# A change to a kernel

A Trainium2 kernel in raw Bass. Each change is traced through the code before it is run; then its result is given, and at the end why.

## The inputs

From the reference program:

~~~python
D_MODEL = 1024
BATCH = 1
SEQ = 512
DEPTH = 2
CHUNK = 128
A_GROUPS = 4
A_GROUP_DIM = 128
A_WIDTH = A_GROUPS * A_GROUP_DIM
DIL_WINDOWS = (128, 512, 2048)
DIL_RATES = (1, 4, 16)
N_DIL = 3
B_HEADS = 8
B_HEAD_DIM = 64
B_WIDTH = B_HEADS * B_HEAD_DIM
ROPE_DIM = B_HEAD_DIM // 4
ROPE_THETA = 500000.0
C_WIDTH = 512
C_KERNEL = 31
D_WIDTH = 512
D_KERNEL = 3
D_FF = -(-8 * D_MODEL // (3 * 256)) * 256
EPS = 1e-6
NEG_INF = -1e30
AB_IN = 2 * A_WIDTH + 3 * N_DIL * B_HEADS * B_HEAD_DIM
AB_OUT = A_WIDTH + B_WIDTH
CD_IN = 2 * C_WIDTH + 3 * D_WIDTH
CD_OUT = C_WIDTH + D_WIDTH
N_AB = (DEPTH + 1) // 2
N_CD = DEPTH // 2
kernel_name = 'hybrid_gmlp_dilattn_conformer_shortconv'
_drawn_inputs = setup_inputs
def setup_inputs(seed: int = 0) -> dict:
    key = jax.random.key(seed)
    ks = jax.random.split(key, 24)
    f32 = jnp.float32
    def nrm(k, shape, scale):
        return jax.random.normal(k, shape, f32) * scale
    def gain(k, shape):
        return 1.0 + 0.05 * jax.random.normal(k, shape, f32)
    return {
        'x': jax.random.normal(ks[0], (BATCH, SEQ, D_MODEL), f32),
        'ab_norm_g': gain(ks[1], (N_AB, D_MODEL)),
        'ab_w_in': nrm(ks[2], (N_AB, D_MODEL, AB_IN), D_MODEL ** -0.5),
        'sgu_norm_g': gain(ks[3], (N_AB, A_WIDTH)),
        'sgu_norm_b': nrm(ks[4], (N_AB, A_WIDTH), 0.02),
        'sgu_w': nrm(ks[5], (N_AB, A_GROUPS, CHUNK, CHUNK), 0.5 * CHUNK ** -0.5),
        'sgu_bias': gain(ks[6], (N_AB, A_GROUPS, CHUNK)),
        'q_norm_g': gain(ks[7], (N_AB, N_DIL, B_HEAD_DIM)),
        'k_norm_g': gain(ks[8], (N_AB, N_DIL, B_HEAD_DIM)),
        'ab_w_out': nrm(ks[9], (N_AB, AB_OUT, D_MODEL), AB_OUT ** -0.5),
        'cd_norm_g': gain(ks[10], (N_CD, D_MODEL)),
        'cd_w_in': nrm(ks[11], (N_CD, D_MODEL, CD_IN), D_MODEL ** -0.5),
        'conv_c_w': nrm(ks[12], (N_CD, C_KERNEL, C_WIDTH), C_KERNEL ** -0.5),
        'conv_c_b': nrm(ks[13], (N_CD, C_WIDTH), 0.02),
        'c_ln_g': gain(ks[14], (N_CD, C_WIDTH)),
        'c_ln_b': nrm(ks[15], (N_CD, C_WIDTH), 0.02),
        'conv_d_w': nrm(ks[16], (N_CD, D_KERNEL, D_WIDTH), D_KERNEL ** -0.5),
        'cd_w_out': nrm(ks[17], (N_CD, CD_OUT, D_MODEL), CD_OUT ** -0.5),
        'ffn_norm_g': gain(ks[18], (DEPTH, D_MODEL)),
        'ffn_w_gate': nrm(ks[19], (DEPTH, D_MODEL, D_FF), D_MODEL ** -0.5),
        'ffn_w_up': nrm(ks[20], (DEPTH, D_MODEL, D_FF), D_MODEL ** -0.5),
        'ffn_w_down': nrm(ks[21], (DEPTH, D_FF, D_MODEL), D_FF ** -0.5),
    }
def setup_inputs(seed=0):
    import zlib
    import numpy as np
    out = dict(_drawn_inputs(seed))
    spreads = {}
    factors = {'sgu_norm_g': 5.646,
     'sgu_norm_b': 26.966,
     'q_norm_g': 8.0,
     'k_norm_g': 8.0,
     'conv_c_b': 4.637,
     'c_ln_g': 3.362,
     'c_ln_b': 8.0,
     'sgu_bias': 3.072}
    for name, (base, spread) in spreads.items():
        noise = np.random.default_rng([zlib.crc32(name.encode()), seed]).standard_normal(out[name].shape)
        drawn = base * np.exp(spread * noise) if base else spread * noise
        out[name] = __import__('jax').numpy.asarray(drawn.astype(out[name].dtype))
    for name, factor in factors.items():
        out[name] = (out[name] * factor).astype(out[name].dtype)
    return out
~~~

## The kernel

This version passes the check below. Parts that the changes do not touch are left out, as marked.

~~~python
from contextlib import ExitStack
import concourse.bass as bass
from concourse import mybir
F32 = mybir.dt.float32
F32R = mybir.dt.float32r
I32 = mybir.dt.int32
ALU = mybir.AluOpType
ACT = mybir.ActivationFunctionType
P = 128
T = 512
D = 1024
KD = D // P
FF = 2816
NF = FF // P
TB = T // P
HALF = NF // 2
PAIRS = 4
NB_SLOTS = 9
A_SLOTS = 8
AB_SLOTS = A_SLOTS + NB_SLOTS * PAIRS + NB_SLOTS
GU_SLOTS = 2 * NF
DN_SLOTS = 2 * KD
CD_SLOTS = 20
CDO_SLOTS = 8
C_TAPS = 31
D_TAPS = 3
KEYS = T + 2 * P
EPS = 1e-6
# ... lines 29 to 31 left out
S_FFN0 = AB_SLOTS
S_DN0 = S_FFN0 + GU_SLOTS
S_CD = S_DN0 + DN_SLOTS
S_FFN1 = S_CD + CD_SLOTS + CDO_SLOTS
S_DN1 = S_FFN1 + GU_SLOTS
V_QK = 0
V_AB, V_F0, V_CD, V_F1 = 6, 14, 22, 30
V_CW = 38
V_CB = V_CW + 4 * C_TAPS
V_LG = V_CB + 4
V_LB = V_LG + 4
V_DW = V_LB + 4
V_N = V_DW + 4 * D_TAPS
C_ID = 0
# ... lines 46 to 50 left out
MISC = 2
SC = 3
PT = 5
OB = 7
STAT, BC = 7, 6
def build(nc, x_cls, x_nat, w_ab, w_dn0, w_cd, w_dn1, vecs_d, consts_d, rows_d, sguw_d, masks_d, rope_d, out):
    with ExitStack() as ctx:
        def alloc(c, name, shape, dt=F32):
            return c.enter_context(nc.sbuf_tensor(name, shape, dt))
        def sem(name):
            return ctx.enter_context(nc.semaphore(name))
        xres = alloc(ctx, "xres", [P, KD, T])
        xg_hi = alloc(ctx, "xg_hi", [P, KD, T], F32R)
        xg_lo = alloc(ctx, "xg_lo", [P, KD, T], F32R)
# ... lines 65 to 67 left out
        sq_acc = alloc(ctx, "sq_acc", [P, T])
        sq_buf = alloc(ctx, "sq_buf", [P, 2, T])
        tmp = alloc(ctx, "tmp", [P, 2, T])
        vecs = alloc(ctx, "vecs", [P, V_N])
# ... lines 72 to 82 left out
        ident = consts[:, C_ID:C_ID + P]
        with ExitStack() as ab:
# ... lines 85 to 91 left out
            with ExitStack() as a:
                vg = alloc(a, "vg", [P, 4, T])
# ... lines 94 to 104 left out
        with ExitStack() as ffn:
            h_hi = alloc(ffn, "h_hi", [P, NF, T], F32R)
            h_lo = alloc(ffn, "h_lo", [P, NF, T], F32R)
            g_act = alloc(ffn, "g_act", [P, 2, T])
        with ExitStack() as cd:
            ccat_hi = alloc(cd, "ccat_hi", [P, KD, T], F32R)
            ccat_lo = alloc(cd, "ccat_lo", [P, KD, T], F32R)
            c_in = alloc(cd, "c_in", [P, 4, T])
            c_acc = alloc(cd, "c_acc", [P, 4, T])
            c_gate = alloc(cd, "c_gate", [P, 2, T])
            c_sig = alloc(cd, "c_sig", [P, 2, T])
# ... lines 116 to 126 stand in the diff
        dve = sem("dve")
        xh_ready, xg_ready, sq_ready, sq_used = sem("xh_ready"), sem("xg_ready"), sem("sq_ready"), sem("sq_used")
        stat_ready, rstd_tok, bc_ready, rstd_ready = (
            sem(n) for n in ("stat_ready", "rstd_tok", "bc_ready", "rstd_ready"))
        a_lin, gelu_done, sguw_masked, vt_ready, ln_ready, mix_ready, cat_f, cat_h, cat_l = (
            sem(n) for n in ("a_lin", "gelu_done", "sguw_masked", "vt_ready", "ln_ready", "mix_ready",
                             "cat_f", "cat_h", "cat_l"))
        qkv_used, qk_cur_ready = sem("qkv_used"), sem("qk_cur_ready")
        scores_ready, scores_used, exp_done, probs_ready, pt_ready, pt_out, pv_done = (
            sem(n) for n in ("scores_ready", "scores_used", "exp_done", "probs_ready", "pt_ready", "pt_out",
                             "pv_done"))
        misc_ready, misc_used, rq_ready = sem("misc_ready"), sem("misc_used"), sem("rq_ready")
        out_ready, out_used = sem("out_ready"), sem("out_used")
        up_used, lin_ready, silu_done, h_f, h_h, h_ready, dn_used = (
# ... lines 141 to 146 stand in the diff
            return raw[:, (s % 3) * KD * P:(s % 3 + 1) * KD * P]
        def raw_late(q, tiles):
            return raw[:, (q % 4) * HALF * P:((q % 4) * HALF + tiles) * P]
        def hi_lo_ab(s):
            o = (s % 3) * 16 * P
            return split[:, o:o + KD * P], split[:, o + KD * P:o + 2 * KD * P]
        def hi_lo_late(q, tiles):
            o = (q % 2) * 22 * P
            return split[:, o:o + tiles * P], split[:, o + tiles * P:o + 2 * tiles * P]
# ... lines 156 to 161 left out
        def _(sp):
            def load(dst, src, s_):
                sp.dma_start(dst, src).then_inc(s_, 16)
# ... lines 165 to 177 stand in the diff
            with sp.Fori(1, 6) as i:
                for b in range(3):
                    sp.wait_ge(lo_ready, 3 * i + (b - 2))
                    slot(w_ab, 3 * i + b, raw_ab(b), raw3[b])
            sp.wait_ge(xg_ready, KD)
            sp.wait_ge(sq_used, KD)
# ... lines 184 to 211 left out
        def _(pool):
# ... lines 213 to 215 left out
            def lo_part(s, src, hi_lo):
                hi, lo = hi_lo
                pool.wait_ge(hi_ready, s + 1)
                pool.tensor_tensor(lo, src, hi.bitcast(F32), ALU.subtract).then_inc(lo_ready, 1)
            with pool.Fori(0, 17) as i:
                for b in range(3):
# ... lines 222 to 254 stand in the diff
                if s >= 3:
                    act.wait_ge(slot_done, s - 2)
                act.activation(hi_lo_ab(s)[0], raw_ab(s), ACT.Copy).then_inc(hi_ready, 1)
                act.wait_ge(a_lin, j + 1)
                dst = vg[:, j, :] if j < 4 else u[:, j - 4, :]
                act.activation(natural(dst), classes(tmp[:, j % 2, :]), ACT.Gelu).then_inc(gelu_done, 1)
# ... lines 261 to 274 left out
            def pair_stage(st, attn, proj=True):
                for j in range(NB_SLOTS):
# ... lines 277 to 280 left out
                    if attn and j < 8:
                        attention_softmax(j, n)
                    if not (isinstance(st, int) and s + 2 >= AB_SLOTS):
                        act.wait_ge(raw3[(j + 1) % 3], 16 * (3 * st + (S_PAIR + j + 2) // 3 + 1))
# ... lines 285 to 291 stand in the diff
                        bank = MISC if j == 8 else j % 2
                        if j < 6:
                            if attn:
                                act.wait_ge(qk_cur_ready, 6 * st)
                            act.activation(qk_next[:, j, :], ps[:, bank, :], ACT.Copy)
                            if j >= 2:
                                act.wait_ge(misc_ready, misc_ssq(st, j // 2 - 1, attn))
# ... lines 299 to 303 left out
                        else:
                            if j == 6 and attn:
                                act.wait_ge(misc_ready, misc_base(st, attn) + 3)
                            act.activation(v_raw[:, j - 6, :], ps[:, bank, :], ACT.Copy).then_inc(qkv_used, 1)
                if attn:
                    concat_hi(st + 3, 4 + st, tmp[:, 0, :])
            pair_stage(0, False)
# ... lines 311 to 342 stand in the diff
                                act.activation(dst, g_act[:, 1, :], ACT.Copy).then_inc(h_h, 1)
                n = GU_SLOTS // 4
# ... lines 345 to 368 stand in the diff
                    n_cat += 1
                if q == 21:
                    for i in range(4):
                        act.wait_ge(xc_ready, i + 1)
                        act.wait_ge(sq_used, 3 * KD + i - 1)
                        act.activation(sq_buf[:, i % 2, :], c_acc[:, i, :], ACT.Square).then_inc(sq_ready, 1)
                if q == 22:
                    for i in range(4):
                        act.wait_ge(cn_ready, i + 1)
                        act.activation(c_in[:, i, :], c_acc[:, i, :], ACT.Silu, scale=vecs[:, V_LG + i:V_LG + i + 1],
                                       bias=vecs[:, V_LB + i:V_LB + i + 1]).then_inc(csilu_done, 1)
# ... lines 380 to 394 stand in the diff
        def _(pe):
            def passes(out_, hi, lo, t, m_hi, m_lo, first, last):
                w_hi, w_lo = hi[:, t * P:(t + 1) * P], lo[:, t * P:(t + 1) * P]
                pe.matmul(out_, w_hi, m_hi, start=first, stop=False)
                pe.matmul(out_, w_hi, m_lo, start=False, stop=False)
                return pe.matmul(out_, w_lo, m_hi, start=False, stop=last)
            def project(s, hi_lo, bank, act_hi, act_lo, kts=range(KD), ready=None):
                pe.wait_ge(lo_ready, s + 1)
                for t, k in enumerate(kts):
                    if ready is not None:
                        pe.wait_ge(ready[0], ready[1] + k + 1)
                    last = passes(ps[:, bank, :], *hi_lo, t, act_hi[:, k, :], act_lo[:, k, :], t == 0,
                                  t == len(kts) - 1)
                last.then_inc(slot_done, 1)
            def norm_sums(which, mean_col):
                pe.wait_ge(sq_used, (8, 16, 24, 28, 36)[which - 1])
                for r in range(TB):
                    last = pe.matmul(ps[:, STAT, r:r + 1], sq_acc[:, r * P:(r + 1) * P],
                                     consts[:, mean_col:mean_col + 1], start=True, stop=True)
                last.then_inc(stat_ready, 1)
            def norm_spread(which):
                pe.wait_ge(rstd_tok, which)
                for r in range(TB):
                    last = pe.transpose(ps[:, BC, r * P:(r + 1) * P],
                                        rstd_t[:, r:r + 1].to_broadcast([P, P]), ident)
                last.then_inc(bc_ready, 1)
# ... lines 421 to 432 stand in the diff
                rows_ = slice(64 * h, 64 * h + 64)
                cls = slice(r * P, (r + 1) * P)
                if j:
# ... lines 436 to 440 left out
            def turn(n):
                pe.wait_ge(probs_ready, n + 1)
                for c in range(KEYS // P):
                    last = pe.transpose(probsT[:, c * P:(c + 1) * P], prob[:, c * P:(c + 1) * P], ident)
                last.then_inc(pt_ready, 1)
            def weigh(j, n):
# ... lines 447 to 449 left out
                for c, (g, blk) in enumerate(blocks):
                    last = pe.matmul(ps[64 * h:64 * h + 64, OB, r * P:(r + 1) * P],
# ... lines 452 to 472 left out
            def head_spread(b, t, k, st):
                misc_done_before(k)
                pe.wait_ge(rq_ready, 3 * st + b + 1)
                for r in range(TB):
                    c = (t * TB + r) * 2
                    last = pe.transpose(ps[:, MISC, r * P:(r + 1) * P],
                                        wide[:, c * 64:(c + 2) * 64], ident)
                last.then_inc(misc_ready, 1)
            def pair_stage(st, attn, proj=True):
                base = misc_base(st, attn)
                nv = 3 if attn else 0
                for j in range(NB_SLOTS):
# ... lines 485 to 495 left out
                    if attn and j == 1:
                        turn_v(2, st, base + 2)
                    if proj:
                        if j in (2, 4, 6):
                            head_sums(j // 2 - 1, base + nv + 3 * (j // 2 - 1), st)
# ... lines 501 to 513 stand in the diff
                            pe.wait_ge(qkv_used, 9 * st + j - 1)
# ... lines 515 to 521 stand in the diff
                            pe.wait_ge(qkv_used, 9 * st)
                        else:
# ... lines 524 to 535 stand in the diff
                            for c in range(TB):
                                last = pe.matmul(ps[:, SC + g, c * P:(c + 1) * P], vg[:, c, g * P:(g + 1) * P],
                                                 sguw[:, g, :], start=True, stop=True)
                            last.then_inc(mix_ready, 1)
                    if attn and j >= 1:
# ... lines 541 to 552 left out
            for n in range(KD):
                pe.wait_ge(out_used, max(KD, 6 + n))
                last = passes(ps[:, n % 3, :], hi, lo, n, cat_hi[:, KD - 1, :], cat_lo[:, KD - 1, :], True, True)
                last.then_inc(out_ready if n < KD - 1 else slot_done, 1)
            def gate_up(s0, q0, f0, which):
                def body(i, first):
                    for b in range(4):
                        if not first:
                            pe.wait_ge(up_used if b % 2 else lin_ready, 2 * i + (f0 + b // 2 - 1))
                        elif b == 0:
# ... lines 563 to 569 stand in the diff
                    body(i, False)
            xg_base = {2: KD, 3: 2 * KD, 4: 3 * KD}
            norm_index = {2: 2, 3: 3, 4: 5}
            def down(s1, f0, n0):
                def body(i, first):
                    for b in range(4):
                        bank = 4 + b // 2
# ... lines 577 to 588 stand in the diff
                body(0, True)
                with pe.Fori(1, DN_SLOTS // 4) as i:
                    body(i, False)
            gate_up(S_FFN0, 0, 0, 2)
            down(S_DN0, 0, 0)
            e = 0
            pe.wait_ge(dn_used, KD)
            for q in range(CD_SLOTS):
                if e >= 6:
# ... lines 598 to 604 stand in the diff
                q = CD_SLOTS + m
                hi, lo = hi_lo_late(q, KD)
                pe.wait_ge(lo_ready, S_CD + q + 1)
                for n in range(2):
                    pe.wait_ge(cd_used, e - 5)
                    for t in range(4):
                        last = passes(ps[:, e % 6, :], hi, lo, 4 * n + t, ccat_hi[:, 4 * half + t, :],
                                      ccat_lo[:, 4 * half + t, :], t == 0, t == 3)
                    if n == 0:
                        last.then_inc(cdo_ready, 1)
# ... lines 615 to 621 stand in the diff
                last.then_inc(mean_ready, 1)
            pe.wait_ge(ccat_l, 4)
            out_slot(0, 1)
# ... lines 625 to 636 left out
        def _(v):
            order = [0, 0]
            def link(ins, fence=True):
                order[1] += 1
                ins.then_inc(dve, 1)
                if fence:
                    v.wait_ge(dve, order[0] + order[1])
            def gate():
                link(v.memset(gate_cell[:], 0.0), fence=False)
            def rsqrt(n):
                m, y, t, h = (z[:, 0:n] for z in (st_m, st_y, st_t, st_h))
                link(v.tensor_scalar(t.bitcast(I32), m.bitcast(I32), 1, None, ALU.logical_shift_right), fence=False)
                link(v.tensor_scalar(h, m, -0.5, None, ALU.mult))
                link(v.tensor_scalar(y.bitcast(I32), t.bitcast(I32), -1.0, MAGIC, ALU.mult, ALU.add))
                for _ in range(3):
# ... lines 652 to 663 stand in the diff
                rsqrt(TB)
                v.tensor_copy(rstd_t[:], st_y[:, 0:TB]).then_inc(rstd_tok, 1)
                if spread:
                    v.wait_ge(bc_ready, which)
# ... lines 668 to 694 stand in the diff
                gate()
                v.tensor_tensor_reduce(out=sm[:], in0=scores, in1=masks[:, j % TB, :], scale=-0.125, scalar=BIG,
                                       op0=ALU.add, op1=ALU.min, accum_out=nmax[:, j % 2:j % 2 + 1])\
# ... lines 698 to 706 left out
            def head_factors(b, k):
# ... lines 708 to 710 left out
                for t in range(2):
                    ins = v.tensor_tensor(m4[:, t, :, :],
# ... lines 713 to 715 left out
                ins = v.tensor_scalar(st_m[:, 0:16], st_m[:, 0:16], EPS, None, ALU.add)
# ... lines 717 to 753 left out
            def pair_stage(st, attn, proj=True):
                base = misc_base(st, attn)
                nv = 3 if attn else 0
                for j in range(NB_SLOTS):
# ... lines 758 to 773 left out
                    if proj and j in (3, 5, 7):
                        rotate((j - 3) // 2)
                    if attn and j == 0:
                        v_out(1, base + 1)
# ... lines 778 to 784 stand in the diff
                        if j == 0:
                            v.wait_ge(xnat_loaded, 16)
                        v.tensor_tensor(xres[:, j, :], xres[:, j, :], ps[:, j % 2, :], ALU.add).then_inc(out_used, 1)
                if proj:
# ... lines 789 to 810 left out
            def gmlp_gate():
                for g in range(4):
# ... lines 813 to 816 left out
                    bias = rows[:, 2, g * P:(g + 1) * P].unsqueeze(1).to_broadcast([P, TB, P])
# ... lines 818 to 831 left out
            with v.Fori(1, PAIRS) as st:
                order[0], order[1] = (st - 1) * per + start, 0
                pair_stage(st, True)
                assert order[1] == per, order[1]
            order[0], order[1] = 0, start + 3 * per
            pair_stage(PAIRS, True, proj=False)
# ... lines 838 to 844 stand in the diff
                        f = 2 * i + (f0 + h)
                        v.wait_ge(slot_done, 4 * i + (s0 + 2 * h + 1))
                        scaled(tmp[:, 0, :], 2 * h).then_inc(lin_ready, 1)
                        v.wait_ge(slot_done, 4 * i + (s0 + 2 * h + 2))
                        scaled(tmp[:, 1, :], 2 * h + 1).then_inc(up_used, 1)
                        v.wait_ge(up_used, f + 1)
                        v.wait_ge(silu_done, f + 1)
                        v.tensor_tensor(g_act[:, 1, :], g_act[:, 0, :], tmp[:, 1, :], ALU.mult).then_inc(h_f, 1)
# ... lines 853 to 892 stand in the diff
                scaled(tmp[:, i % 2, :], (2 * i) % 6).then_inc(cd_used, 1)
                v.wait_ge(slot_done, S_CD + 2 * i + 2)
                if i >= 2:
# ... lines 896 to 902 stand in the diff
                v.wait_ge(slot_done, S_CD + b + 1)
                scaled(tmp[:, 0, :], b % 6).then_inc(cd_used, 1)
                conv_steps(CONV_STEP, 4)
                v.wait_ge(slot_done, S_CD + b + 2)
                scaled(tmp[:, 1, :], (b + 1) % 6).then_inc(cd_used, 1)
                v.wait_ge(cd_used, b + 2)
# ... lines 909 to 925 left out
            def add_out(m):
                nonlocal e
                for n in range(2):
                    if n == 0:
                        v.wait_ge(cdo_ready, m + 1)
                    else:
                        v.wait_ge(slot_done, S_CD + CD_SLOTS + m + 1)
# ... lines 933 to 945 stand in the diff
            v.wait_ge(bc_ready, 4)
            for i in range(4):
                v.tensor_tensor(c_acc[:, i, :], c_acc[:, i, :], ps[:, BC, :], ALU.mult).then_inc(cn_ready, 1)
            for i in range(4):
# ... lines 950 to 960 stand in the diff
CONV_EARLY = 10
CONV_STEP = 6
def misc_base(st, attn):
    return 9 + 12 * (st - 1) if attn else 0
# ... lines 965 to 969 left out
def kernel(**inputs):
# ... lines 971 to 977 left out
    def slot(w, c, ks=k8):
        return _tiles(w, [c] * len(ks), ks)
# ... lines 980 to 996 left out
    def down(layer):
        w = a["ffn_w_down"][layer]
        return np.stack([slot(w, 128 * n, list(range(HALF * h, HALF * h + HALF))) for n in range(8) for h in range(2)])
    w_ab = np.stack(slots + gate_up(0))
# ... lines 1001 to 1012 left out
    x_cls = np.ascontiguousarray(x.reshape(128, KD, 128, 4).transpose(0, 1, 3, 2).reshape(128, KD, T))
# ... lines 1014 to 1021 left out
    vecs = np.concatenate(qk + [cols(a["ab_norm_g"][0]), cols(a["ffn_norm_g"][0]), cols(a["cd_norm_g"][0]),
                                cols(a["ffn_norm_g"][1]), taps(a["conv_c_w"][0]), cols(a["conv_c_b"][0]),
                                cols(a["c_ln_g"][0]), cols(a["c_ln_b"][0]), taps(a["conv_d_w"][0])], axis=1)
# ... lines 1025 to 1056 left out
    for name in arrays:
        arrays[name] = np.ascontiguousarray(arrays[name])
        args.append(nc.dram_tensor(name, arrays[name].shape, _mybir.dt.float32, kind="ExternalInput").ap())
# ... lines 1060 to 1064 left out
~~~

## The check

Each version is built for the chip and then run in the instruction-level simulator with its race detector on. The run must end, and the outputs must be finite and agree with the reference within bounds. A version can fail by a data race, a semaphore race, a deadlock, NaN or inf, wrong values, a read of memory that it has not written, or a refusal by the build. The simulator fills memory that was never written with NaN and refuses most reads of bytes that still belong to an earlier tile.

## Change 1, to the kernel above

~~~diff
--- before.py
+++ after.py
@@ -116,11 +116,13 @@
             d_y = alloc(cd, "d_y", [P, 2, T])
             d_z = alloc(cd, "d_z", [P, 2, T])
             d_out = alloc(cd, "d_out", [P, 2, T])
+            prods = alloc(cd, "prods", [P, 3, T])
         ps = ctx.enter_context(nc.psum_tensor("ps", [P, 8, T], F32))
         scores = ps[:, SC:SC + 2, :].rearrange("p b t -> p (b t)")[:, 0:KEYS]
         probsT = ps[:, PT:PT + 2, :].rearrange("p b t -> p (b t)")[:, 0:KEYS]
-        x_loaded, xnat_loaded, const_loaded, a_loaded, rope_loaded, masks_loaded = (
-            sem(n) for n in ("x_loaded", "xnat_loaded", "const_loaded", "a_loaded", "rope_loaded", "masks_loaded"))
+        x_loaded = [sem(f"x_loaded_{k}") for k in range(KD)]
+        vecs_loaded, xnat_loaded, const_loaded, a_loaded, rope_loaded, masks_loaded = (
+            sem(n) for n in ("vecs_loaded", "xnat_loaded", "const_loaded", "a_loaded", "rope_loaded", "masks_loaded"))
         raw3 = [sem(f"raw3_{i}") for i in range(3)]
         raw4 = [sem(f"raw4_{i}") for i in range(4)]
         hi_ready, lo_ready, slot_done = sem("hi_ready"), sem("lo_ready"), sem("slot_done")
@@ -141,6 +143,7 @@
             sem(n) for n in ("up_used", "lin_ready", "silu_done", "h_f", "h_h", "h_ready", "dn_used"))
         cd_used, cgate_act, ccat_f, ccat_h, ccat_l, conv, mean_ready, xc_ready = (
             sem(n) for n in ("cd_used", "cgate_act", "ccat_f", "ccat_h", "ccat_l", "conv", "mean_ready", "xc_ready"))
+        c_ready, prod_ready, prod_added = sem("c_ready"), sem("prod_ready"), sem("prod_added")
         cn_ready, csilu_done, cdo_ready, stored = (
             sem(n) for n in ("cn_ready", "csilu_done", "cdo_ready", "stored"))
         def raw_ab(s):
@@ -165,13 +168,14 @@
             def slot(dram, index, dst, s_):
                 load(dst, dram[index, :, :] if isinstance(index, int) else
                      dram[bass.ds(index, 1), :, :].rearrange("a p n -> p (a n)"), s_)
-            load(vecs[:], vecs_d, const_loaded)
             slot(w_ab, 0, raw_ab(0), raw3[0])
+            load(vecs[:], vecs_d, vecs_loaded)
             for k in range(KD):
-                load(xres[:, k, :], x_cls[:, k, :], x_loaded)
+                load(xres[:, k, :], x_cls[:, k, :], x_loaded[k])
+                if k in (3, 7):
+                    s = k // 4 + 1
+                    slot(w_ab, s, raw_ab(s), raw3[s])
             load(consts[:], consts_d, const_loaded)
-            for s in (1, 2):
-                slot(w_ab, s, raw_ab(s), raw3[s])
             load(sguw[:], sguw_d, a_loaded)
             load(rows[:], rows_d, a_loaded)
             load(rope[:], rope_d, rope_loaded)
@@ -222,33 +226,51 @@
                     lo_part(3 * i + b, raw_ab(b), hi_lo_ab(b))
             for s in (51, 52):
                 lo_part(s, raw_ab(s), hi_lo_ab(s))
-            for start, n, tiles in ((S_FFN0, GU_SLOTS, KD), (S_DN0, DN_SLOTS, HALF),
-                                    (S_CD, CD_SLOTS + CDO_SLOTS + GU_SLOTS, KD), (S_DN1, DN_SLOTS, HALF)):
+            def lo_phase(start, n, tiles):
                 with pool.Fori(0, n // 4) as i:
                     for b in range(4):
                         lo_part(4 * i + (start + b), raw_late(b, tiles), hi_lo_late(b, tiles))
+            lo_phase(S_FFN0, GU_SLOTS, KD)
+            lo_phase(S_DN0, DN_SLOTS, HALF)
+            d = 1
+            for q in range(20):
+                lo_part(S_CD + q, raw_late(q, KD), hi_lo_late(q, KD))
+                for _ in range(2 if q >= 3 else 0):
+                    if d < C_TAPS:
+                        pool.wait_ge(prod_ready, d + 1)
+                        if d > 1:
+                            pool.wait_ge(prod_added, d - 1)
+                        pool.tensor_tensor(c_acc[:, 0, d:T], c_acc[:, 0, d:T], prods[:, d % 3, 0:T - d], ALU.add)\
+                            .then_inc(prod_added, 1)
+                        d += 1
+            assert d == C_TAPS
+            lo_phase(S_CD + 20, CDO_SLOTS + GU_SLOTS, KD)
+            lo_phase(S_DN1, DN_SLOTS, HALF)
         @block.scalar
         def _(act):
             def hi_late(s, q, tiles, fills):
                 act.wait_ge(raw4[q % 4], fills)
                 act.wait_ge(slot_done, s - 1)
                 act.activation(hi_lo_late(q, tiles)[0], raw_late(q, tiles), ACT.Copy).then_inc(hi_ready, 1)
-            def norm_tiles(which, col):
-                for k in range(KD):
-                    if which == 0:
-                        act.wait_ge(x_loaded, 16 * KD)
-                    act.activation(xg_hi[:, k, :], xres[:, k, :], ACT.Identity,
-                                   scale=vecs[:, col + k:col + k + 1]).then_inc(xh_ready, 1)
-                for k in range(KD):
-                    m = KD * which + k
-                    if m >= 2:
-                        act.wait_ge(sq_used, m - 1)
-                    act.activation(sq_buf[:, k % 2, :], xres[:, k, :], ACT.Square).then_inc(sq_ready, 1)
-            act.wait_ge(const_loaded, 32)
-            for s in range(2):
+            def x_hi(k, col):
+                gain = vecs[:, col + k:col + k + 1]
+                act.activation(xg_hi[:, k, :], xres[:, k, :], ACT.Identity, scale=gain).then_inc(xh_ready, 1)
+            def x_square(k, h, m):
+                if m >= 2:
+                    act.wait_ge(sq_used, m - 1)
+                act.activation(sq_buf[:, h, :], xres[:, k, :], ACT.Square).then_inc(sq_ready, 1)
+            def first_hi(s):
                 act.wait_ge(raw3[s], 16)
                 act.activation(hi_lo_ab(s)[0], raw_ab(s), ACT.Copy).then_inc(hi_ready, 1)
-            norm_tiles(0, V_AB)
+            first_hi(0)
+            act.wait_ge(vecs_loaded, 16)
+            for k in range(KD):
+                act.wait_ge(x_loaded[k], 16)
+                x_hi(k, V_AB)
+                if k == 4:
+                    first_hi(1)
+            for k in range(KD):
+                x_square(k, k % 2, k)
             for j in range(A_SLOTS):
                 s = j + 2
                 act.wait_ge(raw3[s % 3], 16 * (s // 3 + 1))
@@ -285,7 +307,7 @@
                         act.wait_ge(slot_done, s)
                         act.activation(hi_lo_ab(j + 1)[0], raw_ab(j + 1), ACT.Copy).then_inc(hi_ready, 1)
                     if proj:
-                        if not attn and j == 4:
+                        if not attn and j == 6:
                             for g in range(4):
                                 concat_hi(g, g + 1, tmp[:, g % 2, :])
                         act.wait_ge(slot_done, s + 1)
@@ -311,32 +333,25 @@
             with act.Fori(1, PAIRS) as st:
                 pair_stage(st, True)
             pair_stage(PAIRS, True, proj=False)
-            def ffn(layer, s0, which, col, q0, f0):
-                for q in range(2):
-                    hi_late(s0 + q, q, KD, 16 * ((q0 + q) // 4 + 1))
-                if which is not None:
-                    for k in range(KD):
-                        act.wait_ge(x_final[which], x_count[which] + k + 1)
-                        act.activation(xg_hi[:, k, :], xres[:, k, :], ACT.Identity,
-                                       scale=vecs[:, col + k:col + k + 1]).then_inc(xh_ready, 1)
-                    for k in range(KD):
-                        m = KD * which + k
-                        act.wait_ge(sq_used, m - 1)
-                        act.activation(sq_buf[:, k % 2, :], xres[:, k, :], ACT.Square).then_inc(sq_ready, 1)
-            x_final = {1: out_used, 2: dn_used, 3: cd_used}
-            x_count = {1: 8, 2: 0, 3: 28}
+            hi_late(S_FFN0, 0, KD, 16)
+            for k in range(KD):
+                act.wait_ge(out_used, KD + k + 1)
+                x_hi(k, V_F0)
+            hi_late(S_FFN0 + 1, 1, KD, 16)
+            for k in range(KD):
+                x_square(k, k % 2, KD + k)
             def gate_up(s0, q0, f0, next_tiles):
                 hi_late(s0 + 2, 2, KD, 16 * (q0 // 4 + 1))
                 def body(i, last):
                     for h in range(2):
                         f = 2 * i + (f0 + h)
-                        act.wait_ge(lin_ready, f + 1)
-                        act.activation(g_act[:, 0, :], tmp[:, 0, :], ACT.Silu).then_inc(silu_done, 1)
                         for e in range(2):
                             b = 2 * h + e + 3
                             tiles = next_tiles if last and b >= 4 else KD
                             hi_late(4 * i + (s0 + b), b % 4, tiles, 64 * 0 + 16 * (i + (q0 // 4 + b // 4 + 1)))
                             if e == 0:
+                                act.wait_ge(lin_ready, f + 1)
+                                act.activation(g_act[:, 0, :], tmp[:, 0, :], ACT.Silu).then_inc(silu_done, 1)
                                 act.wait_ge(h_f, f + 1)
                                 dst = h_hi[:, f - f0, :] if isinstance(i, int) else \
                                     h_hi[:, bass.ds(2 * i + h, 1), :].rearrange("p a t -> p (a t)")
@@ -345,24 +360,55 @@
                 with act.Fori(0, n - 1) as i:
                     body(i, False)
                 body(n - 1, True)
-            def down(s1, q1):
-                with act.Fori(0, DN_SLOTS // 4 - 1) as i:
+            def down(s1, q1, col=None, m0=0):
+                def body(i, last):
                     for b in range(3, 7):
-                        hi_late(4 * i + (s1 + b), b % 4, HALF, 16 * (i + (q1 // 4 + b // 4 + 1)))
-                hi_late(s1 + DN_SLOTS - 1, 3, HALF, 16 * (q1 // 4 + DN_SLOTS // 4))
-            ffn(0, S_FFN0, 1, V_F0, 0, 0)
+                        tiles = HALF if b == 3 or not last else KD
+                        if b == 3 or not last or col is not None:
+                            hi_late(4 * i + (s1 + b), b % 4, tiles, 16 * (i + (q1 // 4 + b // 4 + 1)))
+                        if col is not None and b in (3, 5):
+                            n = 2 * i + (b - 3) // 2
+                            act.wait_ge(dn_used, n + 1)
+                            x_hi(n, col)
+                            x_square(n, (b - 3) // 2, n + m0)
+                        if last and b == 5:
+                            break
+                for i in range(DN_SLOTS // 4):
+                    body(i, i == DN_SLOTS // 4 - 1)
             gate_up(S_FFN0, 0, 0, HALF)
-            down(S_DN0, GU_SLOTS)
+            down(S_DN0, GU_SLOTS, V_CD, 2 * KD)
             q_cd = GU_SLOTS + DN_SLOTS
-            ffn(1, S_CD, 2, V_CD, q_cd, 0)
-            n_sig = n_cat = 0
+            n_cat = 0
+            products = [0]
+            def pool_tap():
+                d = products[0]
+                if d == C_TAPS:
+                    return
+                w = V_CW + C_TAPS - 1 - d
+                if d == 0:
+                    act.wait_ge(c_ready, 1)
+                    act.activation(c_acc[:, 0, :], c_in[:, 0, :], ACT.Identity, scale=vecs[:, w:w + 1],
+                                   bias=vecs[:, V_CB:V_CB + 1]).then_inc(prod_ready, 1)
+                else:
+                    if d > 3:
+                        act.wait_ge(prod_added, d - 3)
+                    act.activation(prods[:, d % 3, :], c_in[:, 0, :], ACT.Identity, scale=vecs[:, w:w + 1])\
+                        .then_inc(prod_ready, 1)
+                products[0] += 1
             for q in range(CD_SLOTS + CDO_SLOTS):
+                hi_late(S_CD + q + 2, (q + 2) % 4, KD, 16 * ((q_cd + q + 2) // 4 + 1))
                 if q < 8 and q % 2:
                     i = q // 2
                     act.wait_ge(cd_used, 2 * i + 2)
                     act.activation(c_sig[:, i % 2, :], c_gate[:, i % 2, :], ACT.Sigmoid).then_inc(cgate_act, 1)
-                if q + 2 < CD_SLOTS + CDO_SLOTS:
-                    hi_late(S_CD + q + 2, (q + 2) % 4, KD, 16 * ((q_cd + q + 2) // 4 + 1))
+                if 1 <= q < 17:
+                    for _ in range(2):
+                        pool_tap()
+                if q >= 24:
+                    for k in (2 * (q - 24), 2 * (q - 24) + 1):
+                        act.wait_ge(cd_used, 28 + k + 1)
+                        x_hi(k, V_F1)
+                        x_square(k, k % 2, 3 * KD + 4 + k)
                 if 8 <= q < 20 and (q - 8) % 3 == 2:
                     act.wait_ge(ccat_f, n_cat + 1)
                     act.activation(ccat_hi[:, 4 + n_cat, :], d_out[:, n_cat % 2, :], ACT.Copy).then_inc(ccat_h, 1)
@@ -380,15 +426,6 @@
                         act.wait_ge(csilu_done, i + 1)
                         act.activation(ccat_hi[:, i, :], c_in[:, i, :], ACT.Copy).then_inc(ccat_h, 1)
             q_f1 = q_cd + CD_SLOTS + CDO_SLOTS
-            for q in range(2):
-                hi_late(S_FFN1 + q, q, KD, 16 * ((q_f1 + q) // 4 + 1))
-            for k in range(KD):
-                act.wait_ge(cd_used, 28 + k + 1)
-                act.activation(xg_hi[:, k, :], xres[:, k, :], ACT.Identity,
-                               scale=vecs[:, V_F1 + k:V_F1 + k + 1]).then_inc(xh_ready, 1)
-            for k in range(KD):
-                act.wait_ge(sq_used, 3 * KD + 4 + k - 1)
-                act.activation(sq_buf[:, k % 2, :], xres[:, k, :], ACT.Square).then_inc(sq_ready, 1)
             gate_up(S_FFN1, q_f1, NF, HALF)
             down(S_DN1, q_f1 + GU_SLOTS)
         @block.tensor
@@ -421,12 +458,12 @@
             def norm(which, mean_col=C_1024):
                 norm_sums(which, mean_col)
                 norm_spread(which)
-            pe.wait_ge(const_loaded, 32)
             for j in range(A_SLOTS):
-                if j >= 2:
-                    pe.wait_ge(a_lin, j - 1)
-                project(j, hi_lo_ab(j), j % 2, xg_hi, xg_lo, ready=(xg_ready, 0) if j == 0 else None)
-                if j == 0:
+                if j >= 5:
+                    pe.wait_ge(a_lin, j - 4)
+                project(j, hi_lo_ab(j), j % 5, xg_hi, xg_lo, ready=(xg_ready, 0) if j == 0 else None)
+                if j == 1:
+                    pe.wait_ge(const_loaded, 16)
                     norm(1)
             def score(j, n):
                 h, r = divmod(j, TB)
@@ -501,13 +538,6 @@
                         if j in (3, 5, 7):
                             b = (j - 3) // 2
                             head_spread(b, 1, base + nv + 3 * b + 2, st)
-                        if not attn and j == 0:
-                            pe.wait_ge(gelu_done, 4)
-                            for c in range(TB):
-                                for g in range(4):
-                                    last = pe.transpose(ps[:, SC + c, g * P:(g + 1) * P],
-                                                        vg[:, g, c * P:(c + 1) * P], ident)
-                                last.then_inc(vt_ready, 1)
                         if j == 8:
                             misc_done_before(base + nv + 9)
                         elif j >= 2:
@@ -515,7 +545,7 @@
                         elif attn:
                             pe.wait_ge(qkv_used, 9 * st - 3 + j + 1)
                         else:
-                            pe.wait_ge(a_lin, A_SLOTS - 1 + j)
+                            pe.wait_ge(a_lin, 6 + j)
                         project(s, hi_lo_ab(S_PAIR + j), MISC if j == 8 else j % 2, xg_hi, xg_lo)
                     if not proj and j < 8:
                         if j < 2:
@@ -524,12 +554,20 @@
                             pe.wait_ge(out_used, j - 1)
                         project(s, hi_lo_ab(S_PAIR + j), j % 2, cat_hi, cat_lo, kts=range(KD - 1),
                                 ready=(cat_l, 0) if j == 0 else None)
+                    if proj and not attn and j == 0:
+                        pe.wait_ge(gelu_done, 4)
+                        pe.wait_ge(a_lin, A_SLOTS)
+                        for c in range(TB):
+                            for g in range(4):
+                                last = pe.transpose(ps[:, SC + c, g * P:(g + 1) * P],
+                                                    vg[:, g, c * P:(c + 1) * P], ident)
+                            last.then_inc(vt_ready, 1)
                     if attn and j == 0:
                         turn_v(1, st, base + 1)
                     if proj and j in (2, 4, 6):
                         b = j // 2 - 1
                         head_spread(b, 0, base + nv + 3 * b + 1, st)
-                    if proj and not attn and j == 3:
+                    if proj and not attn and j == 5:
                         pe.wait_ge(ln_ready, 4)
                         pe.wait_ge(sguw_masked, 1)
                         for g in range(4):
@@ -563,7 +601,7 @@
                             pe.wait_ge(*((out_used, 2 * KD) if which == 2 else (cd_used, CD_SLOTS + 2 * CDO_SLOTS)))
                         project(4 * i + (s0 + b), hi_lo_late(b, KD), b, xg_hi, xg_lo,
                                 ready=(xg_ready, xg_base[which]) if first and b == 0 else None)
-                        if first and b == 0:
+                        if first and b == 1:
                             norm(norm_index[which])
                 body(0, True)
                 with pe.Fori(1, GU_SLOTS // 4) as i:
@@ -577,12 +615,12 @@
                         hi, lo = hi_lo_late(b, HALF)
                         s_ = 4 * i + (s1 + b)
                         pe.wait_ge(lo_ready, s_ + 1)
-                        if first and b == 0:
-                            pe.wait_ge(h_ready, f0 + NF)
                         if not first and b % 2 == 0:
                             pe.wait_ge(dn_used, 2 * i + (n0 + b // 2 - 1))
                         for t in range(HALF):
                             k = (b % 2) * HALF + t
+                            if first and b < 2:
+                                pe.wait_ge(h_ready, f0 + k + 1)
                             last = passes(ps[:, bank, :], hi, lo, t, h_hi[:, k, :], h_lo[:, k, :], k == 0,
                                           k == NF - 1)
                         last.then_inc(slot_done, 1)
@@ -598,7 +636,7 @@
                     pe.wait_ge(cd_used, e - 5)
                 project(S_CD + q, hi_lo_late(q, KD), e % 6, xg_hi, xg_lo, ready=(xg_ready, 2 * KD) if q == 0 else None)
                 e += 1
-                if q == 0:
+                if q == 1:
                     norm(3)
             def out_slot(m, half):
                 nonlocal e
@@ -615,7 +653,8 @@
                     e += 1
                 last.then_inc(slot_done, 1)
             def channel_mean():
-                pe.wait_ge(conv, 4 * C_TAPS)
+                pe.wait_ge(conv, 3 * C_TAPS)
+                pe.wait_ge(prod_added, C_TAPS - 1)
                 for i in range(4):
                     last = pe.matmul(ps[:, BC, :], consts[:, C_AVG:C_AVG + P], c_acc[:, i, :], start=(i == 0),
                                      stop=(i == 3))
@@ -652,12 +691,12 @@
                     link(v.tensor_tensor(t, y, y, ALU.mult))
                     link(v.tensor_tensor(t, t, h, ALU.mult))
                     link(v.scalar_tensor_tensor(out=y, in0=t, scalar=1.5, in1=y, op0=ALU.add, op1=ALU.mult))
-            def norm_lo(which, col):
-                for k in range(KD):
-                    v.wait_ge(xh_ready, KD * which + k + 1)
-                    v.scalar_tensor_tensor(out=xg_lo[:, k, :], in0=xres[:, k, :], scalar=vecs[:, col + k:col + k + 1],
-                                           in1=xg_hi[:, k, :].bitcast(F32), op0=ALU.mult, op1=ALU.subtract)\
-                        .then_inc(xg_ready, 1)
+            def x_lo(k, col, count):
+                gain = vecs[:, col + k:col + k + 1]
+                v.wait_ge(xh_ready, count)
+                v.scalar_tensor_tensor(out=xg_lo[:, k, :], in0=xres[:, k, :], scalar=gain,
+                                       in1=xg_hi[:, k, :].bitcast(F32), op0=ALU.mult, op1=ALU.subtract)\
+                    .then_inc(xg_ready, 1)
             def norm_finish(which, spread=True):
                 v.wait_ge(stat_ready, which)
                 link(v.tensor_scalar(st_m[:, 0:TB], ps[:, STAT, 0:TB], EPS, None, ALU.add))
@@ -668,27 +707,27 @@
                     v.tensor_copy(rstd_b[:], ps[:, BC, :]).then_inc(rstd_ready, 1)
                     v.wait_ge(rstd_ready, rstd_count[which])
             rstd_count = {1: 1, 2: 2, 3: 3, 5: 4}
-            def norm(which, index, col, sq_first):
-                norm_lo(which, col)
-                add_squares_done(KD, sq_first)
-                norm_finish(index)
-            def add_squares_done(count, first):
-                for k in range(count):
-                    v.wait_ge(sq_ready, first + k + 1)
-                    src = sq_buf[:, k % 2, :]
-                    ins = v.tensor_copy(sq_acc[:], src) if k == 0 else v.tensor_tensor(sq_acc[:], sq_acc[:], src, ALU.add)
-                    ins.then_inc(sq_used, 1)
-                    v.wait_ge(sq_used, first + k + 1)
+            def add_square(h, m, restart=False):
+                v.wait_ge(sq_ready, m + 1)
+                if restart:
+                    v.tensor_copy(sq_acc[:], sq_buf[:, h, :]).then_inc(sq_used, 1)
+                else:
+                    v.wait_ge(sq_used, m)
+                    v.tensor_tensor(sq_acc[:], sq_acc[:], sq_buf[:, h, :], ALU.add).then_inc(sq_used, 1)
             def scaled(dst, bank):
                 return v.tensor_tensor(dst, ps[:, bank, :], rstd_b[:], ALU.mult)
-            v.wait_ge(const_loaded, 32)
-            norm(0, 1, V_AB, 0)
+            v.wait_ge(vecs_loaded, 16)
+            for k in range(KD):
+                x_lo(k, V_AB, k + 1)
+            for k in range(KD):
+                add_square(k % 2, k, restart=(k == 0))
+            norm_finish(1)
             link(v.tensor_tensor(rstd_t2[:], rstd_t[:], rstd_t[:], ALU.mult))
             for j in range(A_SLOTS):
                 v.wait_ge(slot_done, j + 1)
                 if j >= 2:
                     v.wait_ge(gelu_done, j - 1)
-                scaled(tmp[:, j % 2, :], j % 2).then_inc(a_lin, 1)
+                scaled(tmp[:, j % 2, :], j % 5).then_inc(a_lin, 1)
             def scores_to_softmax(j, n):
                 v.wait_ge(masks_loaded, 16)
                 v.wait_ge(scores_ready, n + 1)
@@ -778,7 +817,7 @@
                     if proj and j in (2, 4, 6):
                         b = j // 2 - 1
                         head_scale(b, 0, base + nv + 3 * b + 1)
-                    if proj and not attn and j == 4:
+                    if proj and not attn and j == 6:
                         gmlp_gate()
                     if not proj and j < 8:
                         v.wait_ge(slot_done, S_PAIR + 9 * st + j + 1)
@@ -838,7 +877,11 @@
             for n in range(KD):
                 v.wait_ge(*((out_ready, n + 1) if n < KD - 1 else (slot_done, AB_SLOTS)))
                 v.tensor_tensor(xres[:, n, :], xres[:, n, :], ps[:, n % 3, :], ALU.add).then_inc(out_used, 1)
-            v.wait_ge(out_used, 2 * KD)
+                if n >= 1:
+                    x_lo(n - 1, V_F0, KD + n)
+            x_lo(KD - 1, V_F0, 2 * KD)
+            for k in range(KD):
+                add_square(k % 2, KD + k, restart=(k == 0))
             def gate_up(s0, f0):
                 with v.Fori(0, NF // 2) as i:
                     for h in range(2):
@@ -853,40 +896,36 @@
                         v.wait_ge(h_h, f + 1)
                         hi, lo = (z[:, bass.ds(2 * i + h, 1), :].rearrange("p a t -> p (a t)") for z in (h_hi, h_lo))
                         v.tensor_tensor(lo, g_act[:, 1, :], hi.bitcast(F32), ALU.subtract).then_inc(h_ready, 1)
-            def down(s1, n0):
-                with v.Fori(0, KD // 2) as i:
-                    for h in range(2):
-                        v.wait_ge(slot_done, 4 * i + (s1 + 2 * h + 2))
-                        x_ = xres[:, bass.ds(2 * i + h, 1), :].rearrange("p a t -> p (a t)")
-                        v.tensor_tensor(x_, x_, ps[:, 4 + h, :], ALU.add).then_inc(dn_used, 1)
-            norm(1, 2, V_F0, KD)
+            def down(s1, n0, col=None, m0=0):
+                for n in range(KD):
+                    v.wait_ge(slot_done, s1 + 2 * n + 2)
+                    v.tensor_tensor(xres[:, n, :], xres[:, n, :], ps[:, 4 + n % 2, :], ALU.add).then_inc(dn_used, 1)
+                    if col is not None:
+                        x_lo(n, col, m0 + n + 1)
+                        add_square(n % 2, m0 + n, restart=(n == 0))
+            norm_finish(2)
             gate_up(S_FFN0, 0)
-            down(S_DN0, 0)
-            v.wait_ge(dn_used, KD)
-            norm(2, 3, V_CD, 2 * KD)
-            taps = [0]
-            plan = []
-            for pair in (0, 2):
-                for d in range(C_TAPS):
-                    plan += [(pair, d), (pair + 1, d)]
+            down(S_DN0, 0, V_CD, 2 * KD)
+            norm_finish(3)
+            steps = {i: [] for i in range(1, 4)}
             def conv_steps(count, ready):
-                while count and taps[0] < len(plan):
-                    i, d = plan[taps[0]]
-                    if i >= ready:
+                while count:
+                    open_ = [i for i in range(1, ready) if len(steps[i]) < C_TAPS]
+                    if not open_:
                         return
+                    i = min(open_, key=lambda t: steps[t][-1] if steps[t] else -1)
+                    d = len(steps[i])
                     w = V_CW + i * C_TAPS + C_TAPS - 1 - d
-                    k = taps[0]
-                    if k >= 2:
-                        v.wait_ge(conv, k - 1)
                     if d == 0:
                         ins = v.tensor_scalar(c_acc[:, i, :], c_in[:, i, :], vecs[:, w:w + 1],
                                               vecs[:, V_CB + i:V_CB + i + 1], ALU.mult, ALU.add)
                     else:
+                        v.wait_ge(conv, steps[i][-1])
                         ins = v.scalar_tensor_tensor(out=c_acc[:, i, d:T], in0=c_in[:, i, 0:T - d],
                                                      scalar=vecs[:, w:w + 1], in1=c_acc[:, i, d:T], op0=ALU.mult,
                                                      op1=ALU.add)
                     ins.then_inc(conv, 1)
-                    taps[0] += 1
+                    steps[i].append(sum(map(len, steps.values())) + 1)
                     count -= 1
             for i in range(4):
                 v.wait_ge(slot_done, S_CD + 2 * i + 1)
@@ -896,7 +935,8 @@
                     v.wait_ge(cgate_act, i - 1)
                 scaled(c_gate[:, i % 2, :], (2 * i + 1) % 6).then_inc(cd_used, 1)
                 v.wait_ge(cgate_act, i + 1)
-                link(v.tensor_tensor(c_in[:, i, :], tmp[:, i % 2, :], c_sig[:, i % 2, :], ALU.mult))
+                v.tensor_tensor(c_in[:, i, :], tmp[:, i % 2, :], c_sig[:, i % 2, :], ALU.mult).then_inc(c_ready, 1)
+                v.wait_ge(c_ready, i + 1)
                 conv_steps(CONV_EARLY if i >= 1 else 0, i + 1)
             for i in range(4):
                 b = 8 + 3 * i
@@ -933,13 +973,14 @@
                     t = 2 * (m % 4) + n
                     v.tensor_tensor(xres[:, t, :], xres[:, t, :], ps[:, e % 6, :], ALU.add).then_inc(cd_used, 1)
                     e += 1
-            conv_steps(len(plan), 4)
+            conv_steps(3 * C_TAPS, 4)
             add_out(0)
             add_out(1)
             v.wait_ge(mean_ready, 1)
             for i in range(4):
                 v.tensor_tensor(c_acc[:, i, :], c_acc[:, i, :], ps[:, BC, :], ALU.subtract).then_inc(xc_ready, 1)
-            add_squares_done(4, 3 * KD)
+            for i in range(4):
+                add_square(i % 2, 3 * KD + i, restart=(i == 0))
             add_out(2)
             norm_finish(4, spread=False)
             add_out(3)
@@ -950,11 +991,14 @@
                 v.wait_ge(ccat_h, 4 + i + 1)
                 v.tensor_tensor(ccat_lo[:, i, :], c_in[:, i, :], ccat_hi[:, i, :].bitcast(F32), ALU.subtract)\
                     .then_inc(ccat_l, 1)
-            v.wait_ge(cd_used, CD_SLOTS + 8)
             for m in range(4, 8):
+                v.wait_ge(cd_used, e - 6)
                 add_out(m)
-            v.wait_ge(cd_used, CD_SLOTS + 16)
-            norm(3, 5, V_F1, 3 * KD + 4)
+                for k in (2 * m - 8, 2 * m - 7):
+                    x_lo(k, V_F1, 3 * KD + k + 1)
+                for k in (2 * m - 8, 2 * m - 7):
+                    add_square(k % 2, 3 * KD + 4 + k, restart=(k == 0))
+            norm_finish(5)
             gate_up(S_FFN1, NF)
             down(S_DN1, KD)
 LOOP_STEPS = 8 * 2 + 3 * (2 + 12 + 5)
~~~

### Trace

1. The hunks in order.
- Allocation: `prods` [P,3,T]; `x_loaded` becomes eight semaphores; `vecs_loaded`, `c_ready`, `prod_ready` and `prod_added` are new.
- SP: loads reordered.
- Pool: `lo_phase`, plus channel-0 conv additions.
- ACT: start-up, FFN0 norm, gate/up order, `down` carrying the next norm, CD taps, FFN1 norm inside q≥24.
- PE: A phase on banks j%5, norms one slot later, vt transposes after project 0, mix at j=5, per-tile `h_ready`, new `channel_mean` waits.
- DVE: `x_lo`/`add_square`, gate at j=6, unrolled `down`, conv over channels 1..3, second-half `add_out`.

2. Space and semaphores. `prods` adds 6 KiB to the `cd` group. The printed `cd` buffers come to well under the `ffn` group's 92 KiB (two of 44 KiB plus 4), which closed before it, so the peak need not grow. About a dozen semaphores are added, against the 256 on the core, of which some are reserved.

3. Start-up. `vecs` is waited for by ACT and DVE through `vecs_loaded` 16. `consts` alone now raises `const_loaded` to 16, and PE waits 16 before `norm(1)`, its first use of consts. DVE reads `xres` only after `xh_ready`, which ACT raises after `x_loaded[k]`. Any hidden wait on the old count would matter, but none is printed.

4. Could PE hang before `norm(1)` at j=1? Project 1 needs `first_hi(1)`, issued at k==4 with no dependence on DVE. Squares follow, `sq_used` reaches 8, and stats proceed. No cycle.

5. A-phase banks. Project j=5 returns to bank 0 and waits `a_lin` 1; j=7 uses bank 2 and waits 3. Pair slot 0 (bank 0, last held by j=5) waits 6; slot 1 (bank 1, j=6) waits 7. The transposes into banks 3..6 follow `a_lin, A_SLOTS`, which covers A tiles 3 and 4, and BC since rstd_b was copied before any `a_lin`. MISC (bank 2, j=7) is also behind that wait.

6. Mix and gate moved by two slots. Do banks 3..6 get reused by scores before the gate has read them? At st=1, PE waits `qk_cur_ready` 6 before its first score; DVE raises it by the copies into `qk_cur`, which follow the gate. Closed. At j=6 ACT converts slot 7 before `concat_hi`, and PE's project 6, behind `head_sums`, needs only `qkv_used` 6, so DVE's `head_scale` can finish before the gate. The LN lines are hidden.

7. FFN0 norm. DVE adds tile n and raises `out_used` 9+n. ACT x_hi(k) waits 9+k; DVE x_lo(n-1) waits `xh_ready` 8+n, which needs only `out_used` 8+n. It terminates. `hi_late` for S_FFN0=53 waits `slot_done` 52, so slot 51 on split tiles 0..16 is done; slot 54 waits 53 before overwriting slot 52. PE's b=1 weights precede the squares on ACT, so moving `norm` to b==1 is not circular.

8. `add_square`. Restart at m=8, 16, 24, 28 overwrites `sq_acc`; PE's earlier read ended with `stat_ready`, awaited in `norm_finish`. Other trips wait `sq_used` m. ACT square m waits m-1, so half m%2 is free; 24+4=28 keeps parity.

9. Gate/up order. ACT converts slot 4i+3 before silu of f=2i, needing slots through 4i+1; PE's bank waits there name f at most 2i-1. At the last trip, slot S_DN0+1's conversion needs all gate slots; S_DN0+2's needs slot S_DN0, hence `h_ready` 11 only. S_DN0+1 needs 22, and f=21's silu has issued by then. PE's waits f0+k+1 for b=0,1 cover k=0..21.

10. ACT `down` with the CD norm. First trip: convert slot 3, wait `dn_used` 1, x_hi(0), square m=16. Middle, i=2, b=5: n=5, `dn_used` 6. Last, i=3: b=4 converts S_CD with fills 16·(3+11+2)=256, matching index 60//4+1=16; b=5 converts S_CD+1, then n=7, break. With col None only b=3 runs there. `xg_hi` is overwritten after `dn_used` 1, so gate/up reads are over.

11. Could the Pool taps deadlock? Pool at q'=3 does lo(3), then d=1,2; at 17 d=29,30, so the assert holds at 31. ACT at q issues d=2q-2 and 2q-1. Pool's d=2q'-4 comes from ACT iteration q'-1, which waits for slots through q'-1, whose lo parts precede. ACT's d=2q-1 waits `prod_added` 2q-4, given by Pool at q'=q after lo(q), whose hi was made at q-2. At q=10 ACT issues its taps before the `ccat_f` wait, and PE slot 10 needs lo(10), which follows d=14 from ACT q=8. No cycle.

12. Tap data. `prod_ready` d+1 covers tap 0 and product d. Buffer d%3 is rewritten after `prod_added` d-3. Pool waits its own previous addition, which meets the Trainium skill's warning that consecutive GPSIMD instructions are no barrier between cores. Is `c_acc` channel 0 complete for the mean? `channel_mean` waits `prod_added` 30 and `conv` 93, and DVE's subtract follows `mean_ready`. ACT's later silu into `c_in` tile 0 follows that chain too.

13. DVE conv. `steps[i]` stores the semaphore count of that step, since the sum plus one is taken before append. Each accumulation waits for its predecessor. The `c_in` read follows `c_ready` i+1, replacing the link. The total is 3·31=93.

14. Second output half. At m=4, e=28, DVE waits `cd_used` 22, which covers tiles 0 and 1 from m=0; m=7 waits 28. ACT at q=24 waits 29 and 30; x_lo then waits `xh_ready` 25 and 26. Square m=30 at q=25 waits 29, available from `add_square` 28. `hi_late` at q=27 waits slot m=7, whose PE waits are 29 and 30. Conversions 28 and 29 are the first FFN1 slots, replacing the removed pair. `xg_hi` rewriting follows slot 24, past all CD projections.

15. Aliased memory: FFN1 writes `h_hi` after its own projections, which come after all conv and product reads through `cd_used` 36. That closes it.

16. Weighing. No fault follows from the printed lines. The riskiest new access is Pool's read-modify-write of `c_acc[:, 0, d:T]` feeding the mean, closed by `pe.wait_ge(prod_added, C_TAPS - 1)`. Residual risk lies in hidden lines around the gate and `const_loaded`. The forecast is a pass.

Verdict before the run: it passes the check (chance of passing: 86 in 100).

### Result

The version passed the check.

## Why change 1 passed

A near version deadlocked:

~~~text
DeadlockException: Deadlock detected!
simulate(): machine quiescent with 55 timeline(s) still parked — deadlock:
  core 0 I-1222: parked on SemWait { wait: SyncWait { sync_type: semaphore, id: 163, ant_name: Some("cd_used"), wait_mode: sem_ge_imm, wait_value: Some(2), wait_reg: None }, receive_overhead_ns: 8 }
  core 0 I-3724: parked on SemWait { wait: SyncWait { sync_type: semaphore, id: 122, ant_name: Some("lo_ready"), wait_mode: sem_ge_imm, wait_value: Some(117), wait_reg: None }, receive_overhead_ns: 29 }
~~~

From that version to this one (the hunks that bear on the fault; 4 others are left out):

~~~diff
--- before.py
+++ after.py
@@ -397,9 +397,9 @@
                 products[0] += 1
             for q in range(CD_SLOTS + CDO_SLOTS):
+                hi_late(S_CD + q + 2, (q + 2) % 4, KD, 16 * ((q_cd + q + 2) // 4 + 1))
                 if q < 8 and q % 2:
                     i = q // 2
                     act.wait_ge(cd_used, 2 * i + 2)
                     act.activation(c_sig[:, i % 2, :], c_gate[:, i % 2, :], ACT.Sigmoid).then_inc(cgate_act, 1)
-                hi_late(S_CD + q + 2, (q + 2) % 4, KD, 16 * ((q_cd + q + 2) // 4 + 1))
                 if 1 <= q < 17:
                     for _ in range(2):
@@ -637,5 +637,5 @@
                 project(S_CD + q, hi_lo_late(q, KD), e % 6, xg_hi, xg_lo, ready=(xg_ready, 2 * KD) if q == 0 else None)
                 e += 1
-                if q == 3:
+                if q == 1:
                     norm(3)
             def out_slot(m, half):
~~~

The easiest place to break was the start of the CD stage, where three engines wait on each other. DVE issues no `scaled(...)` there before `norm_finish(3)`, which needs `stat_ready` from PE's `norm(3)`. ACT's sigmoid waits `act.wait_ge(cd_used, 2 * i + 2)`.

The near version ran `norm(3)` at `if q == 3:`, and ACT met the sigmoid wait at q = 1 before `hi_late(S_CD + q + 2, ...)`, the conversion of slot S_CD+3. S_CD is 53 + 44 + 16 = 113, so that slot's `project` waits `lo_ready` 117. The message prints both ends: `cd_used` 2 (I-1222, likely ACT) and `lo_ready` 117 (I-3724, likely PE). PE wanted the slot ACT had not converted; ACT wanted DVE's scaled tiles; DVE wanted PE's sums.

Here `if q == 1:` runs the norm after slots S_CD and S_CD+1, which `down` has already converted. `hi_late` also precedes the sigmoid wait. By the code each edit alone breaks this cycle; neither alone was run. The original had the sigmoid first too, protected by `if q == 0:` on the norm. The rule is from the code: a wait must not stand, in its queue, before the work its increment needs.

On a chip. No chip run of this version is shown, and a pass in the simulator leaves that open.

The trace in hindsight. The forecast was right, but no step traced the place where the near version hung. Step 4 asks the cycle question for `norm(1)` and step 7 for FFN0; step 11 closes "No cycle" on Pool's taps without `norm(3)`, `stat_ready` 3 and the sigmoid's `cd_used` 2. Step 10 does establish that `down` converts S_CD and S_CD+1, half of the needed reason.

Two details are false. Step 7 has "slot 51 on split tiles 0..16". 51 % 3 is 0, so its sixteen tiles are 0 to 15; the conclusion stands. Step 6 says that ACT converts slot 7 at j=6; the fill count there names `S_PAIR + j + 2`, so it is pair slot 8 (slot 7 was converted at j=5), and that conclusion stands too.

Steps 3 and 6 leaned on left-out lines (other `const_loaded` waits, the LN part, some `qkv_used` increments). The pass settles those doubts for the simulator only.

To carry over. When a change moves a norm later in PE's projection loop, check that every weight slot projected before it is converted on ACT ahead of any ACT wait that needs the norm's result.
